# A change to a kernel

A Trainium2 kernel in raw Bass. Each change is traced through the code before it is run; then its result is given, and at the end why.

## The inputs

From the reference program:

~~~python
D_MODEL = 1024
BATCH = 1
SEQ = 512
DEPTH = 2
MIX_WIDTH = 2 * D_MODEL
RET_WIDTH = MIX_WIDTH // 4
SSD_WIDTH = MIX_WIDTH // 2
FOX_WIDTH = MIX_WIDTH // 4
RET_HEAD_DIM = 128
RET_HEADS = RET_WIDTH // RET_HEAD_DIM
SSD_HEAD_DIM = 64
SSD_HEADS = SSD_WIDTH // SSD_HEAD_DIM
SSD_GROUPS = 2
SSD_STATE = 128
CONV_K = 4
CONV_DIM = SSD_WIDTH + 2 * SSD_GROUPS * SSD_STATE
FOX_HEAD_DIM = 64
FOX_HEADS = FOX_WIDTH // FOX_HEAD_DIM
CHUNK = 128
Q_BLOCK = 128
ROPE_BASE = 10000.0
EPS = 1e-6
IN_SIZES = (RET_WIDTH, RET_WIDTH, RET_WIDTH, RET_WIDTH,
            CONV_DIM, SSD_HEADS, SSD_WIDTH,
            FOX_WIDTH, FOX_WIDTH, FOX_WIDTH, FOX_WIDTH,
            FOX_HEADS)
N_IN = sum(IN_SIZES)
IN_OFFSETS = tuple(int(v) for v in np.cumsum(IN_SIZES)[:-1])
HEAD_DIM = 64
N_A_LAYERS = DEPTH // 2
N_B_LAYERS = DEPTH - N_A_LAYERS
MEM_LEN = 256
MEM_HEADS = 4
MEM_W = MEM_HEADS * HEAD_DIM
RWKV_HEADS = (D_MODEL - MEM_W) // HEAD_DIM
RWKV_W = RWKV_HEADS * HEAD_DIM
def setup_inputs(seed=0):
    out = dict(first_inputs(seed))
    for name, value in second_inputs(seed + 1).items():
        if name != "x":
            out[name + "_2"] = value
    return out
def setup_inputs(seed=0):
    import zlib
    import numpy as np
    out = dict(_drawn_inputs(seed))
    spreads = {}
    factors = {'norm_g': 4.22,
     'conv_b': 5.12,
     'ssd_norm_g': 6.94,
     'b_forget': 2.754,
     'ffn_pre_norm_2': 4.432,
     'mix_norm_2': 3.249,
     'ffn_post_norm_2': 5.507,
     'mem_norm_2': 8.0,
     'mem_q_norm_2': 8.0,
     'mem_k_norm_2': 8.0,
     'a_w_up_2': 4.86,
     'a_a0_2': 3.374,
     'a_kk_scale_2': 56.28,
     'a_k_a_2': 5.947,
     'a_lnx_g_2': 36.013,
     'a_lnx_b_2': 64.0,
     'b_q_norm_2': 8.0,
     'kv_norm_2': 8.0,
     'kv_k_norm_2': 8.0,
     'rel_bias_2': 13.362}
    for name, (base, spread) in spreads.items():
        noise = np.random.default_rng([zlib.crc32(name.encode()), seed]).standard_normal(out[name].shape)
        drawn = base * np.exp(spread * noise) if base else spread * noise
        out[name] = __import__('jax').numpy.asarray(drawn.astype(out[name].dtype))
    for name, factor in factors.items():
        out[name] = (out[name] * factor).astype(out[name].dtype)
    return out
~~~

## The kernel

This version passes the check below. Parts that the changes do not touch are left out, as marked.

~~~python
from contextlib import ExitStack, contextmanager
import numpy as np
import concourse.bass as bass
from concourse import mybir
F32 = mybir.dt.float32
F32R = mybir.dt.float32r
U32 = mybir.dt.uint32
I32 = mybir.dt.int32
ALU = mybir.AluOpType
ACT = mybir.ActivationFunctionType
AX_X = mybir.AxisListType.X
P = 128
T = 512
NT = T // P
D = 1024
KD = D // P
DEPTH = 2
# ... lines 18 to 22 left out
SSD_HEADS, SSD_DIM = 16, 64
# ... lines 24 to 29 left out
DTF_F = 32
NDTF = 64
# ... lines 32 to 43 left out
DIL_HEADS = 4
# ... lines 45 to 59 left out
    at, out = 0, {}
# ... lines 61 to 88 left out
def const_tables():
    i = np.arange(P)
    row, col = i[:, None], i[None, :]
    pick = (row % NDTF == np.arange(NDTF)).astype(float)
# ... lines 93 to 116 left out
    at, where, arrays = 0, {}, []
# ... lines 118 to 149 left out
    def inc(self, k=1):
        self.total += k
        return self.handle, k
    def ge(self, n):
        return self.handle, self.base + n
    def so_far(self):
        return self.handle, self.total
class Share:
# ... lines 158 to 160 left out
    def inc(self, k=1):
        return self.handle, k
    def ge(self, n):
# ... lines 164 to 169 stand in the diff
def weave(programs):
    heads = [[next(p, None), n, p] for n, p in enumerate(programs)]
    while True:
        left = [h for h in heads if h[0] is not None]
# ... lines 174 to 178 left out
    def sp(self, sp):
        return ()
# ... lines 181 to 188 left out
class Core:
    def __init__(self, nc, ctx, dram):
        self.nc, self.dram, self.ctx = nc, dram, ctx
# ... lines 192 to 201 left out
        self.aux = [ctx.enter_context(nc.psum_tensor(f"aux{s}", [P, T], F32)) for s in range(4)]
# ... lines 203 to 213 left out
        self.at = at
# ... lines 215 to 217 left out
    def place(self, name, shape, kb, dtype=F32):
        return self.nc.alloc_sbuf_tensor_at(name, shape, dtype, offset=self.at + int(kb * 1024))
    def sb(self, name, shape, dtype=F32, ctx=None):
        return (ctx or self.ctx).enter_context(self.nc.sbuf_tensor(name, shape, dtype))
    def sig(self, name):
        if name not in self.signals:
            if self.spare:
                handle, total = self.spare.pop()
            else:
                handle, total = self.ctx.enter_context(self.nc.semaphore(name)), 0
# ... lines 228 to 233 left out
    def share(self, name, n):
        return Share(self.sig(name), n)
    def c(self, name, rows=P):
        at, n = CONST[name]
        return self.const[0:rows, at:at + n]
    def r(self, name):
        at, n = CONST[name]
        return self.rounded[:, at:at + n]
    def v(self, name, j=0, rows=P):
        at, _ = VEC[name]
        return self.vec[0:rows, at + j:at + j + 1]
    def vs(self, name):
        at, n = VEC[name]
# ... lines 247 to 279 left out
    def occupy(self, pe, bank, n=1):
# ... lines 281 to 283 left out
    def load_piece(self, sp, g):
        tensor, at, k = self.stream[g]
        dst = self.raw[g % RING][:, 0:k, :].rearrange("p k m -> p (k m)")
        sp.dma_start(dst, self.dram[tensor][at]).then_inc(self.weights_ready[g % RING].handle, 16)
# ... lines 288 to 304 left out
        self.n, self.ready, self.after, self.pause, self.late = n, ready, after, pause, late
        self.banks, self.step, self.release = banks, step, release
class Linear(Stage):
    def __init__(self, core, segments, at=0.0):
        self.core, self.tiles, self.taken, self.starts, self.banks = core, [], [], [], []
# ... lines 310 to 326 left out
        core.piece = g
    def freed_count(self, engine):
        done = self.core.freed[engine]
# ... lines 330 to 340 left out
    def sp(self, sp):
        def loads():
            core = self.core
            for s, u, g, k, start, end, _ in self.tiles:
                yield end + 2.0
                if g + AHEAD + RING < len(core.stream):
                    sp.wait_ge(core.split_done.handle, g + AHEAD + 1)
                    core.load_piece(sp, g + AHEAD + RING)
        return (loads(),)
# ... lines 350 to 404 left out
        self.core, self.tiles_before = core, tiles_before
# ... lines 406 to 435 left out
    def __init__(self, scale, then=None, after=None, factor=None):
        self.scale, self.then, self.after, self.factor = scale, then, after, factor
# ... lines 438 to 442 left out
        core, x = self.core, self.core.x
# ... lines 444 to 468 left out
class NextOperand:
    def __init__(self, core, gains, pairs, square_gains=(None,), squares=None):
        self.core, self.gains, self.pairs, self.square_gains = core, gains, pairs, square_gains
# ... lines 472 to 477 left out
        core, x = self.core, self.core.x
# ... lines 479 to 486 left out
        core, x = self.core, self.core.x
# ... lines 488 to 493 left out
    def sums(self, pool, j):
        core = self.core
        n = len(self.square_gains)
        for i in range(n):
            src = self.squares[2 * i + j % 2]
            pool.wait_ge(*self.squared.ge(n * j + i + 1))
            if j == 0:
                pool.tensor_copy(core.ss[i][:, :], src).then_inc(*self.summed.inc())
            else:
                pool.wait_ge(*self.summed.ge(n * (j - 1) + i + 1))
                pool.tensor_tensor(core.ss[i][:, :], core.ss[i][:, :], src, ALU.add).then_inc(*self.summed.inc())
# ... lines 505 to 509 left out
class Rstd(Stage):
    def __init__(self, core, at, summed, dst, bank=None, in_bank=False):
        self.core, self.start, self.summed, self.dst = core, at, summed, dst
        self.bank = bank or core.aux[0]
# ... lines 514 to 516 left out
        self.rooted, self.inverted, self.spread, self.made = (
            core.share("rstd_" + s, 1) for s in ("root", "inverse", "spread", "made"))
    def pe(self, pe):
        core, bank = self.core, self.bank
        def sums():
            yield self.start
            pe.wait_ge(*self.summed)
            for t in range(NT):
                mm = pe.matmul(bank[:, t:t + 1], self.src[:, t * P:(t + 1) * P], core.c("ones")[:, 0:1], start=True,
                               stop=True)
            mm.then_inc(*self.total.inc())
        def spreads():
            yield self.start + 2.6
            pe.wait_ge(*self.inverted.ge(1))
            for t in range(NT):
                mm = pe.matmul(bank[:, t * P:(t + 1) * P], column(core.norm_small[:, t:t + 1]), core.c("ident"),
                               start=True, stop=True)
            mm.then_inc(*self.spread.inc())
        return (spreads(),) if self.in_bank else (sums(), spreads())
    def act(self, act):
        core = self.core
# ... lines 538 to 544 left out
        core = self.core
# ... lines 546 to 555 left out
class TwoNorms(Stage):
    def __init__(self, core, at, summed, apply_at):
        self.core, self.start, self.summed, self.apply_at = core, at, summed, apply_at
        self.total, self.rooted, self.step, self.spread, self.made, self.applied = (
            core.share("rstd_" + s, n) for s, n in (("total", 1), ("root", 2), ("step", 5), ("spread", 2), ("made", 2),
                                                    ("applied", KD)))
    def pe(self, pe):
        core = self.core
        def sums():
            yield self.start
            pe.wait_ge(*self.summed)
            for i in range(2):
                for t in range(NT):
                    mm = pe.matmul(core.aux[0][:, i * NT + t:i * NT + t + 1], core.ss[i][:, t * P:(t + 1) * P],
                                   core.c("ones")[:, 0:1], start=True, stop=True)
            mm.then_inc(*self.total.inc())
        def spreads():
            yield self.start + 6.0
            pe.wait_ge(*self.step.ge(5))
            for i in range(2):
                for t in range(NT):
                    mm = pe.matmul(core.aux[i][:, t * P:(t + 1) * P],
                                   column(core.norm_small[:, 2 * i * NT + t:2 * i * NT + t + 1]), core.c("ident"),
                                   start=True, stop=True)
                mm.then_inc(*self.spread.inc())
        return sums(), spreads()
    def dve(self, dve):
        core = self.core
# ... lines 584 to 612 left out
        core = self.core
# ... lines 614 to 663 left out
    def __init__(self, core, op, ready, rstd, rstd_ready, then=None, last=None, after=None, late=NORM_LATE):
# ... lines 665 to 669 left out
        for kind, c in FF_ORDER:
# ... lines 671 to 682 left out
def column(ap, n=P):
    return bass.AP(ap.tensor, ap.offset, [list(ap.ap[0]), [0, n]])
class Startup(Stage):
    def __init__(self, core):
        self.core = core
# ... lines 688 to 691 left out
        self.step, self.rows = core.share("angle_step", 16), core.share("ones_row_made", 1)
# ... lines 693 to 698 left out
    def sp(self, sp):
        def loads():
# ... lines 701 to 710 left out
            for lo, hi in ((0, at), (at + n, CONST_ARRAY.shape[1])):
                if lo < hi:
                    sp.dma_start(core.const[:, lo:hi], core.dram["const"][:, lo:hi]).then_inc(*self.tables.inc(16))
# ... lines 714 to 725 left out
    def act(self, act):
        def work():
            core = self.core
            yield 0.5
            act.dma_start(core.x[:, KD // 2:KD, :], core.dram["x"][:, KD // 2:KD, :]).then_inc(*self.x_loaded[1].inc(16))
# ... lines 731 to 754 left out
    def pe(self, pe):
        def sums():
            for i, j in enumerate(LANDING):
                yield 3.1 + 0.1 * i
                if i == 0:
                    pe.wait_ge(*self.ones.ge(16))
                pe.wait_ge(*self.squared.ge(i + 1))
                for t in range(NT):
                    mm = pe.matmul(self.core.aux[0][:, t:t + 1], self.core.squares[:, j, t * P:(t + 1) * P],
                                   self.core.c("ones")[:, 0:1], start=(i == 0 and t == 0),
                                   stop=(i == KD - 1 and t == NT - 1), skip_group_check=True)
            mm.then_inc(*self.summed.inc())
            yield 9.5
            pe.wait_ge(*self.vec.ge(16))
            yield 13.0
            for i in range(4):
                pe.matmul(self.core.aux[1][:, :], self.core.c("ones"), self.core.x[:, i, :], start=True, stop=True)
            yield 21.0
            pe.wait_ge(*self.tables.ge(self.n_tables))
        return (sums(),)
    def dve(self, dve):
        def angles():
            core = self.core
            ang, k, n = core.ang, core.ang_k, 0
            def step(ins):
                nonlocal n
                n += 1
                ins.then_inc(*self.step.inc())
                dve.wait_ge(*self.step.ge(n))
# ... lines 784 to 819 left out
class Modulation(Stage):
    def __init__(self, core, jobs, rows, slots, sums, cond, at, pace, issuer, apart=0.0):
        self.apart = apart
        self.core, self.jobs, self.slots, self.sums, self.cond = core, jobs, slots, sums, cond
# ... lines 824 to 828 left out
        self.landed = [core.share(f"ada_landed{i}", 16 * len(range(i, chunks, m))) for i in range(m)]
        self.stepped = core.share("ada_step", n * KD)
        self.summed, self.made = core.share("ada_summed", n), core.share("ada_made", 2 * n)
    def load(self, eng, c):
        job, part = divmod(c, self.parts)
        l, kind = self.jobs[job]
# ... lines 835 to 841 left out
        eng.dma_start(self.slots[c % m][:, :, :].rearrange("p k n -> p (k n)"),
                      self.core.dram["ada"][l * 3 + kind][:, first * D:(first + self.rows) * D]
                      ).then_inc(*self.landed[c % m].inc(16))
# ... lines 845 to 849 left out
    def sp(self, sp):
        return (self.loads(("sp", sp)),)
    def act(self, act):
        return (self.loads(("act", act)),)
    def dve(self, dve):
        def rows():
            m, core = len(self.slots), self.core
            for c in range(self.chunks):
# ... lines 858 to 862 left out
                if part == 0 and job >= len(self.sums):
                    dve.wait_ge(*self.summed.ge(job - len(self.sums) + 1))
                dve.wait_ge(*self.landed[c % m].ge(16 * (c // m + 1)))
                for i in range(self.rows):
                    k = part * self.rows + i
                    if k == 0:
                        ins = dve.tensor_scalar(out, self.slots[c % m][:, i, :], core.cond[:, 0:1], None, ALU.mult)
                    else:
                        dve.wait_ge(*self.stepped.ge(job * KD + k))
                        ins = dve.scalar_tensor_tensor(out=out, in0=self.slots[c % m][:, i, :],
                                                       scalar=core.cond[:, k:k + 1], in1=out, op0=ALU.mult,
                                                       op1=ALU.add)
                    ins.then_inc(*self.stepped.inc())
# ... lines 876 to 912 left out
class NormIn(Stage):
    def __init__(self, core, l, rstd_ready, mod_ready, at=0.0, shift_late=0.0):
        self.core, self.l, self.start, self.shift_late = core, l, at, shift_late
        self.rstd_ready, (self.scale_ready, self.shift_ready) = rstd_ready, mod_ready
        self.src, self.hi, self.lo = (core.share("norm_" + s, KD) for s in ("src", "hi", "lo"))
    def dve(self, dve):
        core = self.core
# ... lines 920 to 928 left out
        def lows():
            for j in range(KD):
                yield self.start + self.shift_late + 1.4 * j + 0.5
                dve.wait_ge(*self.hi.ge(j + 1))
                dve.scalar_tensor_tensor(out=core.op[1][:, j, :], in0=core.squares[:, j, :],
                                         scalar=core.mod[:, self.l, j:j + 1],
                                         in1=core.op[0][:, j, :].bitcast(F32), op0=ALU.add,
                                         op1=ALU.subtract).then_inc(*self.lo.inc())
# ... lines 937 to 952 left out
def at(buf, j, lo=0, hi=T):
    return buf[:, j, lo:hi]
class Convolution(Reader):
    def __init__(self, core, l, xbc, sums):
        self.core, self.l, self.xbc, self.sums = core, l, xbc, sums
        self.summed, self.done, self.tap = (core.share("conv_" + s, n) for s, n in (
            ("summed", NXBC), ("done", NXBC), ("tap", 2 * NXBC)))
# ... lines 960 to 963 left out
    def act(self, act, u, bank, end, done):
# ... lines 965 to 974 left out
        act.activation(self.xbc[:, j, CONV_K - 1:CONV_K - 1 + T], self.sums[:, u % 2, :], ACT.Silu
                       ).then_inc(*self.done.inc())
    def dve(self, dve, u, bank, end, done):
        j = self.tile(u)
        yield end + 2.4
        sums = self.sums[:, u % 2, :]
        dve.wait_ge(*self.free(u))
        for k in (2, 1, 0):
            if k < 2:
                dve.wait_ge(*self.tap.ge(2 * u + 2 - k))
            ins = dve.scalar_tensor_tensor(out=sums, in0=self.xbc[:, j, k:k + T], scalar=self.weight(k, j),
# ... lines 986 to 992 stand in the diff
        self.xbc = core.place("ssd_in", [P, NXBC, CONV_K - 1 + T], 0)
        self.out = self.xbc[:, :, CONV_K - 1:CONV_K - 1 + T]
# ... lines 995 to 1001 stand in the diff
        self.sums = core.place("conv_sums", [P, 2, T], X_AT + 8)
        self.xdt = core.squares[:, :, :].rearrange("p (b k) t -> p b (k t)", b=NT)
        self.cum = mixed[0:NDTF, 0:4, :]
        self.conv = Convolution(core, l, self.xbc, self.sums)
        self.units = [(pair, b) for pair in range(SSD_HEADS // 2) for b in range(NT)]
        n = len(self.units)
        self.bias_made, self.soft, self.z_made, self.exped, self.dt_ready, self.cum_made = (
            core.share("soft_" + s, k) for s, k in (("bias", 1), ("act", 1), ("z", 1), ("exp", 2), ("w", 1),
                                                    ("cum", NT + 1)))
# ... lines 1011 to 1018 stand in the diff
        core, mixed, banks = self.core, self.mixed, self.core.acc[0:2]
# ... lines 1020 to 1023 left out
    def times(self, linear, first, pace):
        self.t0, self.tx, self.tm, self.pace = (linear.starts[first], linear.starts[first + 1],
                                                linear.starts[first + 3], pace)
        self.first_tile = linear.freed_of(first)
    class SoftIn(Reader):
        def __init__(self, ssd):
            self.ssd = ssd
        def act(self, act, u, bank, end, done):
# ... lines 1032 to 1037 left out
            act.activation(s.w[0], bank[0:NDTF, :], ACT.Identity, scale=s.core.c("sign", NDTF),
                           bias=s.tiny[0:NDTF, 0:1]).then_inc(s.core.freed["act"].handle, 1)
    def act(self, act):
        core, (z, e, lw, d), tiny = self.core, self.w, self.tiny
        def soft():
            yield self.t0 + 4.5
            act.wait_ge(*self.bias_made.ge(1))
            act.activation(tiny[0:NDTF, 1:2], core.v(f"a_log{self.l}", 0, NDTF), ACT.Exp
                           ).then_inc(*self.soft.inc())
            yield self.t0 + 9.0
            act.wait_ge(*self.z_made.ge(1))
            act.activation(e, e, ACT.Exp, scale=-1.0).then_inc(*self.exped.inc())
            yield self.t0 + 13.0
            act.wait_ge(*self.dt_ready.ge(1))
            act.activation(lw, lw, ACT.Ln).then_inc(*self.exped.inc())
            yield self.t0 + 51.0
            act.wait_ge(*self.cum_made.ge(NT + 1))
# ... lines 1055 to 1069 stand in the diff
                yield self.pair_time(pair) + 3.0
                act.wait_ge(*self.gated.ge(pair + 1))
                act.activation(self.out[:, pair, :], self.mixed[:, SSD_T + pair, :], ACT.Square
                               ).then_inc(*self.squared.inc())
        return soft(), decays(), squares()
    def visit(self, u, lag=0.0):
        return self.tm + 2 * self.pace * (u // 2) + (u % 2) * lag
    def pair_time(self, pair):
        return self.visit(NT * pair + NT) + 0.6
    def dve(self, dve):
        core, (z, e, lw, d), tiny = self.core, self.w, self.tiny
        def soft():
            n = 0
            def step(ins):
                nonlocal n
                n += 1
                ins.then_inc(*self.step.inc())
                dve.wait_ge(*self.step.ge(n))
            yield self.t0 + 4.5
            step(dve.memset(self.xbc[:, :, 0:CONV_K - 1], 0.0))
            dve.tensor_tensor(tiny[0:NDTF, 0:1], core.v(f"dtf_b{self.l}", 0, NDTF), core.c("sign", NDTF),
                              ALU.mult).then_inc(*self.bias_made.inc())
            yield self.t0 + 8.0
            dve.wait_ge(*self.first_tile)
            dve.scalar_tensor_tensor(out=e, in0=z, scalar=-1.0, in1=z, op0=ALU.mult,
                                     op1=ALU.max).then_inc(*self.z_made.inc())
            yield self.t0 + 8.1
            step(dve.memset(self.cum, 0.0))
            dve.wait_ge(*self.soft.ge(1))
            step(dve.tensor_scalar(tiny[0:NDTF, 1:2], tiny[0:NDTF, 1:2], -1.0, None, ALU.mult))
            yield self.t0 + 12.0
            dve.wait_ge(*self.exped.ge(1))
            step(dve.tensor_scalar(lw, e, 1.0, None, ALU.add))
            dve.tensor_scalar(d, lw, -1.0, None, ALU.add).then_inc(*self.dt_ready.inc())
            yield self.t0 + 16.0
# ... lines 1105 to 1108 left out
            yield self.t0 + 20.0
            step(dve.reciprocal(d, d))
            yield self.t0 + 25.0
# ... lines 1112 to 1115 left out
            for b, at in enumerate((32.4, 38.0, 43.6, 43.6)):
                yield self.t0 + at
                dve.tensor_tensor_scan(self.cum[0:SSD_HEADS, b, b * P:T], ones16[:, b * P:T],
                                       d[0:SSD_HEADS, b * P:T], 0.0, ALU.mult, ALU.add
                                       ).then_inc(*self.cum_made.inc())
            yield self.t0 + 49.2
            dve.tensor_tensor_scan(self.cum[DTF_F:DTF_F + FOX_HEADS, 0, :],
                                   core.ones_row[DTF_F:DTF_F + FOX_HEADS, :],
                                   d[DTF_F:DTF_F + FOX_HEADS, :], 0.0, ALU.mult,
                                   ALU.add).then_inc(*self.cum_made.inc())
            yield self.t0 + 54.8
            dve.wait_ge(*self.cum_hi.ge(1))
            dve.tensor_tensor(core.cum[NDTF:P, :, :], self.cum, core.cum[0:NDTF, :, :].bitcast(F32),
                              ALU.subtract).then_inc(*self.cum_lo.inc())
        def prepared():
            yield self.t0 + 60.4
            dve.wait_ge(*self.made.ge(1))
            dve.tensor_copy(self.dt_tok[:, :, :].rearrange("p b c -> p (b c)"),
                            core.aux[0][:, 0:NT * NDTF]).then_inc(*self.kept.inc())
            dve.tensor_scalar(self.ncum[:, :, :].rearrange("p b c -> p (b c)"),
                              core.aux[0][:, NT * NDTF:2 * NT * NDTF], -1.0, None,
                              ALU.mult).then_inc(*self.kept.inc())
            for k in range(1, self.PREP):
                yield self.prep_time(k) + 1.5
                dve.wait_ge(*self.made.ge(k + 1))
                if k == 9:
                    dve.wait_ge(*self.kept.ge(2))
# ... lines 1143 to 1150 stand in the diff
                        self.xdt[:, b, g * T:(g + 1) * T].rearrange("p (h d) -> p h d", d=SSD_DIM),
                        bank[:, :].rearrange("p (h d) -> p h d", d=SSD_DIM),
                        rep(self.dt_tok[:, b, 8 * g:8 * g + 8], SSD_DIM), ALU.mult).then_inc(*self.kept.inc())
        def heads():
            cb, at = self.cb, self.CB_AT
            for u, (pair, b) in enumerate(self.units):
                n = T - b * P
                yield self.visit(u, 2.4) + 3.0
# ... lines 1159 to 1167 stand in the diff
                yield self.pair_time(pair) + 1.0
                dve.wait_ge(*self.done.ge(NT * pair + NT))
                dve.scalar_tensor_tensor(out=out[:, pair, :], in0=out[:, pair, :],
                                         scalar=core.v(f"d_skip{self.l}", pair), in1=core.acc[2 + pair % 2][:, :],
                                         op0=ALU.mult, op1=ALU.add).then_inc(*self.skipped.inc())
                dve.wait_ge(*self.skipped.ge(pair + 1))
# ... lines 1174 to 1179 stand in the diff
            for pair in range(8):
                yield self.pair_time(pair) + 4.0
                pool.wait_ge(*self.squared.ge(pair + 1))
                if pair == 0:
                    for count in self.sums_free:
                        pool.wait_ge(*count)
                    pool.tensor_copy(core.ss[0][:, :], self.out[:, pair, :]).then_inc(*self.summed.inc())
                else:
                    pool.wait_ge(*self.summed.ge(pair))
                    pool.tensor_tensor(core.ss[0][:, :], core.ss[0][:, :], self.out[:, pair, :], ALU.add
                                       ).then_inc(*self.summed.inc())
        return (sums(),)
    def prep_time(self, k):
        if k < 9:
            return max(self.t0 + 61.0, self.tx + 34.0) + 1.8 * (k - 1)
        return max(self.t0 + 76.0 + 7.2 * ((k - 9) // NT), self.tx + 5.6 * (8 + 4 * ((k - 9) // NT)) + 10.0) + 1.8 * ((k - 9) % NT)
    def pe(self, pe):
        core, (z, e, lw, d) = self.core, self.w
        def prepare():
            ident = core.c("ident", NDTF)[:, 0:NDTF]
            yield self.t0 + 57.0
            for count in self.after:
                pe.wait_ge(*count)
            pe.wait_ge(*self.cum_made.ge(NT + 1))
# ... lines 1204 to 1208 left out
            for k in range(1, self.PREP):
# ... lines 1210 to 1219 left out
                else:
# ... lines 1221 to 1223 left out
                    for j in range(4):
# ... lines 1225 to 1245 stand in the diff
                if b == 0 and pair < len(self.banks_free):
                    pe.wait_ge(*self.banks_free[pair])
                if b == 0 and pair >= 2:
                    pe.wait_ge(*self.skipped.ge(pair - 1))
                pe.wait_ge(*self.weighted.ge(u + 1))
# ... lines 1251 to 1260 stand in the diff
        n = len(srcs)
        self.hi, self.lo = core.share("split_tile_hi", n), core.share("split_tile_lo", n)
    def act(self, act):
        def highs():
            for j, src in enumerate(self.srcs):
# ... lines 1266 to 1268 left out
                act.activation(self.pair[0][:, j, :], src, ACT.Identity, scale=self.gain(j) if self.gain else 1.0
                               ).then_inc(*self.hi.inc())
        return (highs(),)
    def dve(self, dve):
        def lows():
            for j, src in enumerate(self.srcs):
# ... lines 1275 to 1277 left out
                if self.gain:
                    ins = dve.scalar_tensor_tensor(out=self.pair[1][:, j, :], in0=src, scalar=self.gain(j),
                                                   in1=hi, op0=ALU.mult, op1=ALU.subtract)
                else:
                    ins = dve.tensor_tensor(self.pair[1][:, j, :], src, hi, ALU.subtract)
                ins.then_inc(*self.lo.inc())
# ... lines 1284 to 1288 left out
class Attention(Stage):
    at, ready = None, ()
    def __init__(self, core, units, banks, probs, probs_t, small):
        self.core, self.units, self.probs, self.probs_t, self.small = core, units, probs, probs_t, small
        self.score_banks, self.turn_banks, self.out_banks = banks
        n = len(units)
        self.scored, self.maxed, self.exped, self.turned, self.copied, self.summed, self.kept, self.inverted = (
            core.share("att_" + s, n) for s in ("scored", "maxed", "exped", "turned", "copied", "summed", "kept",
                                                "inverted"))
# ... lines 1298 to 1304 left out
        core, units, probs = self.core, self.units, self.probs
# ... lines 1306 to 1342 left out
    def act(self, act):
        def exps():
# ... lines 1345 to 1393 left out
        self.core, self.units, self.banks, self.body = core, units, banks, body
# ... lines 1395 to 1423 left out
        self.core, self.ssd, self.mixed, self.gate_free = core, ssd, mixed, gate_free
# ... lines 1425 to 1430 left out
        self.heads = FoxHeads(core, self.q, self.k, v_tok, mixed)
        self.gates = Gates(core, [mixed[:, FOX_T + j, :] for j in range(4)])
    def segments(self, step):
        core, ssd, banks = self.core, self.ssd, self.core.acc[0:2]
# ... lines 1435 to 1445 left out
        self.heads.start, self.heads.pace = start + 9.0, pace
        self.heads.ready = [self.turn_v.done(), ssd.skipped.ge(8)]
# ... lines 1448 to 1450 left out
        self.heads.gated_by = self.gates.made
# ... lines 1452 to 1455 left out
class FoxHeads(Stage):
    def __init__(self, core, q, k, v_tok, mixed):
        self.core, self.q, self.k, self.v_tok, self.mixed = core, q, k, v_tok, mixed
# ... lines 1459 to 1461 left out
        self.units = [(j, t) for j in range(FOX_HEADS // 2) for t in range(NT)]
# ... lines 1463 to 1471 left out
    def pe(self, pe):
        core = self.core
        half = (slice(0, HD), slice(HD, P))
        def scores():
            for u, (j, t) in enumerate(self.units):
# ... lines 1477 to 1481 left out
                    pe.wait_ge(*self.exped.ge(2 * u))
                for e in range(2):
                    pe.matmul(core.aux[e][:, 0:n], self.q[half[e], j, t * P:n], self.k[half[e], j, 0:n], start=True,
                              stop=False, skip_group_check=True)
                for e in range(2):
                    unpick = core.r("unpick")[:, DTF_F + 2 * j + e:DTF_F + 2 * j + e + 1]
                    bank = core.aux[e]
                    pe.matmul(bank[:, 0:n], column(unpick), core.cum[:, 0, 0:n], start=False, stop=False,
                              skip_group_check=True)
                    pe.matmul(bank[:, t * P:n], core.r("r_ident"), core.r("r_neg_q"), start=False, stop=True,
                              skip_group_check=True).then_inc(*self.scored.inc())
# ... lines 1493 to 1517 left out
    def act(self, act):
        core = self.core
        def exps():
# ... lines 1521 to 1542 left out
        core, small = self.core, self.small
# ... lines 1544 to 1579 left out
class Ret(Stage):
    def __init__(self, core, mixed):
        self.core, self.mixed = core, mixed
# ... lines 1583 to 1593 left out
        self.units = [(h, jt) for h in range(RET_HEADS) for jt in range(NT)]
        n = len(self.units)
        self.scored, self.weighted, self.summed = (core.share("ret_" + s, n) for s in (
            "scored", "weighted", "summed"))
# ... lines 1598 to 1605 left out
        core, banks = self.core, self.core.acc[0:2]
# ... lines 1607 to 1624 left out
    def sp(self, sp):
        def load():
            yield self.start
            sp.wait_ge(*self.fox.done())
            sp.dma_start(self.decay[:, :, :], self.core.dram["decay"]).then_inc(*self.loaded.inc(16))
        return (load(),)
    def pe(self, pe):
        core, qk = self.core, self.qk
# ... lines 1633 to 1642 left out
        def scores():
            for u, (h, jt) in enumerate(self.units):
# ... lines 1645 to 1647 left out
                if u >= 2:
                    pe.wait_ge(*self.weighted.ge(u - 1))
                pe.matmul(core.aux[u % 2][:, 0:T - jt * P], qk[:, RET_HEADS + h, jt * P:(jt + 1) * P],
                          qk[:, h, jt * P:T], start=True, stop=True).then_inc(*self.scored.inc())
        def values():
            for u, (h, jt) in enumerate(self.units):
# ... lines 1654 to 1656 left out
                pe.wait_ge(*self.weighted.ge(u + 1))
# ... lines 1658 to 1672 left out
        def spreads():
            for h in range(RET_HEADS):
                yield self.norm_time(h) + 6.0
                pe.wait_ge(*self.inverted.ge(h + 1))
                for t in range(NT):
                    mm = pe.matmul(core.aux[2 + h % 2][:, t * P:(t + 1) * P],
                                   column(core.sums[:, NT * h + t:NT * h + t + 1]), core.c("ident"), start=True,
                                   stop=True)
                mm.then_inc(*self.spread.inc())
# ... lines 1682 to 1684 left out
    def act(self, act):
        core = self.core
# ... lines 1687 to 1695 left out
        def roots():
            for h in range(RET_HEADS):
# ... lines 1698 to 1700 left out
                act.activation(core.roots[:, columns], core.sums[:, columns], ACT.Sqrt).then_inc(*self.rooted.inc())
# ... lines 1702 to 1714 left out
    def dve(self, dve):
        core, qk = self.core, self.qk
# ... lines 1717 to 1728 left out
        def weights():
            for u, (h, jt) in enumerate(self.units):
# ... lines 1731 to 1737 left out
                dve.tensor_tensor(self.w[:, u % 2, 0:n], core.aux[u % 2][:, 0:n], self.decay[:, h, 0:n],
                                  ALU.mult).then_inc(*self.weighted.inc())
        def norm(h):
# ... lines 1741 to 1748 left out
            dve.reciprocal(core.sums[:, columns], core.roots[:, columns]).then_inc(*self.inverted.inc())
            yield self.norm_time(h) + 7.4
            dve.wait_ge(*self.spread.ge(h + 1))
# ... lines 1752 to 1759 left out
        self.core, self.src = core, src
        self.loaded = core.share("x_back", 16)
    def sp(self, sp):
        def load():
            yield self.start
            for count in self.free:
                sp.wait_ge(*count)
            sp.dma_start(self.core.x[:, :, :], self.src).then_inc(*self.loaded.inc(16))
        return (load(),)
class Store(Stage):
    def __init__(self, core, dst, freed, at, name, wait):
        self.core, self.dst, self.freed, self.start, self.wait = core, dst, freed, at, wait
        self.stored = core.share(name, 16 * KD)
    def sp(self, sp):
        def stores():
            core = self.core
            for j in range(KD):
                yield self.start + 5.6 * (j + 1) + 1.0
                sp.wait_ge(*self.freed[j])
                sp.dma_start(self.dst[:, j, :], core.x[:, j, :]).then_inc(*self.stored.inc(16))
            if self.wait:
                sp.wait_ge(*self.stored.ge(16 * KD))
        return (stores(),)
# ... lines 1783 to 1820 left out
class Rwkv(Stage):
# ... lines 1822 to 1834 left out
        self.core, self.shifted = core, shifted
# ... lines 1836 to 1983 left out
    def sp(self, sp):
        def load():
            yield self.start - 4.0
            sp.wait_ge(self.core.tile_done.handle, self.linear.first + sum(
                s.count for s in self.linear.segments[:self.segment]) + 1)
            sp.dma_start(self.lora[:, :, :].rearrange("p k m -> p (k m)"), self.core.dram["lora"]
                         ).then_inc(*self.loaded.inc(16))
            sp.dma_start(self.gate_up[:, :], self.core.dram["gate_up"]).then_inc(*self.loaded.inc(16))
        return (load(),)
# ... lines 1993 to 2199 left out
    def act(self, act):
# ... lines 2201 to 2267 left out
        def unpacks(m):
            X, full = self.x_blocks(m), self.X[m % 2]
            for e in range(2):
# ... lines 2271 to 2276 left out
                for i, rows in enumerate((slice(0, HD), slice(HD, P))):
                    ins = act.activation(self.diagonals_of(full[e], i), self.blocks(X[e])[rows, :, :], ACT.Copy)
# ... lines 2279 to 2308 left out
        def step(ins):
            nonlocal steps
            steps += 1
            ins.then_inc(*self.step.inc())
            dve.wait_ge(*self.step.ge(steps))
# ... lines 2314 to 2652 left out
        def spreads():
            for h in range(DIL * DIL_HEADS):
                yield self.start + 5.0 + 4.0 * h
                if h == 0:
                    pe.wait_ge(*self.loaded.ge(32))
                if h >= 2:
                    pe.wait_ge(*self.kept.ge(h - 1))
                pe.matmul(self.core.aux[2 + h % 2][:, 0:NREL], column(self.table[:, h:h + 1]),
                          self.buckets[:, h // DIL_HEADS, :], start=True, stop=True).then_inc(*self.spread.inc())
# ... lines 2662 to 2716 left out
        def sums():
            for j, g, i, src, n in self.tiles():
                yield self.at[j] + 1.5
                if g and i == 0:
                    pe.wait_ge(*self.rooted.ge(g))
                pe.wait_ge(*self.squared.ge(j + 1))
                pe.matmul(self.sums[0:2 * n, :], core.c("window")[:, 4 - 2 * i:4 - 2 * i + 2 * n], self.square[j % 2],
                          start=(i == 0), stop=(i == n - 1), skip_group_check=True).then_inc(*self.summed.inc())
        def spreads():
            for j, g, i, src, n in self.tiles():
                yield self.at[j - i + n - 1] + 8.4 + 2.0 * i
                if i == 0:
                    pe.wait_ge(*self.inverted.ge(g + 1))
                if j:
                    pe.wait_ge(*self.made.ge(j))
                for e in range(2):
                    mm = pe.matmul(self.spread[e * HD:(e + 1) * HD, :],
                                   column(core.c("ident")[0:2 * n, 2 * i + e:2 * i + e + 1], HD),
                                   self.factor[0:2 * n, :], start=True, stop=True)
                mm.then_inc(*self.spreaded.inc())
# ... lines 2737 to 2750 left out
class PairAttention(Stage):
# ... lines 2752 to 2826 left out
    def act(self, act):
        def exps():
# ... lines 2829 to 2921 left out
class LateAttention(Stage):
    Q_ORDER, MEM_PACE = (6, 7, 0, 2, 4, 1, 3, 5), 10.0
    def __init__(self, core, bias, eps):
# ... lines 2925 to 2961 left out
        for j in range(2):
            for g in range(DIL):
                tile = 2 * g + j
                for t in range(NT):
# ... lines 2966 to 2968 left out
                    heads = [DIL_HEADS * g + 2 * j + e for e in range(2)]
# ... lines 2970 to 3087 left out
    def dve(self, dve):
# ... lines 3089 to 3097 left out
        def mix(j):
# ... lines 3099 to 3109 left out
            sums = [moved[:, :, 2:4], stats[:, j, 1, :, 2:4], stats[:, j, 2, :, 2:4]]
# ... lines 3111 to 3114 left out
            for g in range(DIL):
                ins = dve.tensor_tensor(less[:, g, :, :], best[:, :, :], tops[g], ALU.subtract)
# ... lines 3117 to 3119 left out
            for g in range(DIL):
                ins = dve.tensor_tensor(weight[:, g, :, :], less[:, g, :, :], sums[g], ALU.mult)
# ... lines 3122 to 3129 left out
            for g in range(DIL):
                ins = dve.tensor_tensor(weight[:, g, :, :], less[:, g, :, :], total[:, :, :], ALU.mult)
# ... lines 3132 to 3152 left out
    def scale(self, dve, j, g, weight):
# ... lines 3154 to 3162 left out
class MemPrep(Stage):
# ... lines 3164 to 3178 left out
    def sp(self, sp):
        def load():
            yield self.start - 8.0
            for count in self.raw_free:
                sp.wait_ge(*count)
            sp.dma_start(self.raw[:, :, :], self.core.dram["mem"]).then_inc(*self.landed.inc(16))
        return (load(),)
    def act(self, act):
        def work():
            core = self.core
            for j in range(KD):
# ... lines 3190 to 3197 left out
                for l in range(DEPTH):
                    act.activation(self.part(0, l, j), self.raw[:, j, :], ACT.Copy,
                                   scale=core.v(f"mem_g{l}", j)).then_inc(*self.hi.inc())
# ... lines 3201 to 3223 left out
    def pool(self, pool):
        def sums():
            for j in range(KD):
                yield self.start + self.PACE * j + 2.0
                pool.wait_ge(*self.squared.ge(j + 1))
                if j == 0:
                    pool.tensor_copy(self.sum(), self.square(j)).then_inc(*self.summed.inc())
                else:
                    pool.wait_ge(*self.summed.ge(j))
                    pool.tensor_tensor(self.sum(), self.sum(), self.square(j), ALU.add).then_inc(*self.summed.inc())
# ... lines 3234 to 3298 left out
def program(core):
# ... lines 3300 to 3428 left out
    stored = Store(core, core.dram["out"], core.freed_by[-KD:], linear.starts[-1], "out_stored", True)
# ... lines 3430 to 3547 left out
def kernel(**inputs):
# ... lines 3549 to 3568 left out
    dram = {n: nc.dram_tensor(f"in_{n}", v.shape, mybir.dt.from_np(v.dtype), kind="ExternalInput").ap()
            for n, v in arrays.items()}
# ... lines 3571 to 3576 stand in the diff
    out = run.results[0]["out"]
    return np.ascontiguousarray(out.transpose(1, 0, 2).reshape(D, T).T)[None]
~~~

## The check

Each version is built for the chip and then run in the instruction-level simulator with its race detector on. The run must end, and the outputs must be finite and agree with the reference within bounds. A version can fail by a data race, a semaphore race, a deadlock, NaN or inf, wrong values, a read of memory that it has not written, or a refusal by the build. The simulator fills memory that was never written with NaN and refuses most reads of bytes that still belong to an earlier tile. The race detector takes semaphore waits and drains, with what follows from them, as order. Queue order serves between TensorE's matmuls and transposes, except in the row-tile case below; on another engine it does not order a compute instruction's write after an earlier compute instruction's read, whatever the distance. It also counts as data races, when nothing orders them, two engines on one PSUM bank and 32-partition quadrant, reads included; two matmuls from different row tiles of one tiling mode into one bank and quadrant; and two Pool instructions in which different Q7 cores both read or both write the same 16 partitions, the cores being counted from each operand's start partition. A wait on an engine's compute instruction covers its earlier compute instructions. Most reads of SBUF or PSUM bytes last written under another tensor's name are refused, padding included.

## Change 1, to the kernel above

~~~diff
--- before.py
+++ after.py
@@ -164,6 +164,8 @@
         return self.handle, self.start + n
 def rep(ap, n):
     return bass.AP(ap.tensor, ap.offset, [*[list(d) for d in ap.ap], [0, n]])
+def spread_rows(ap):
+    return bass.AP(ap.tensor, ap.offset, [[0, P], *[list(d) for d in ap.ap]])
 def tiled(ap, n):
     first, *rest = [list(d) for d in ap.ap]
     return bass.AP(ap.tensor, ap.offset, [first, [0, n], *rest])
@@ -986,7 +988,7 @@
                                            in1=sums, op0=ALU.mult, op1=ALU.add)
             ins.then_inc(*(self.tap if k else self.summed).inc())
 class Ssd(Stage):
-    EX, PREP = 3, 17
+    PREP = 17
     CB_AT = [0, T, 2 * T - P, 3 * T - 3 * P]
     def __init__(self, core, l, mixed, spilled):
         self.core, self.l, self.mixed, self.spilled = core, l, mixed, spilled
@@ -995,7 +997,7 @@
         self.dt_tok = core.place("ssd_dt", [P, NT, NDTF], 24.25)
         self.ncum = core.place("ssd_ncum", [P, NT, NDTF], 25.25)
         self.tiny = core.place("ssd_tiny", [P, 4], 26.25)
-        self.ex = [core.place(f"ssd_ex{i}", [P, 2, T], kb) for i, kb in enumerate((32, 36, 26.5))]
+        self.ex = [core.place(f"ssd_ex{b}", [P, 2, T - b * P], kb) for b, kb in enumerate((32, 36, 26.5, 39))]
         self.cb = [core.place(f"ssd_cb{g}", [P, 4 * T - 6 * P], kb) for g, kb in enumerate((76, 81))]
         soft = core.place("ssd_soft", [P, 4, T], X_AT)
         self.w = [soft[0:NDTF, i, :] for i in range(4)]
@@ -1011,8 +1013,10 @@
         self.step, self.cum_hi, self.cum_lo = (core.share(s, k) for s, k in (
             ("soft_step", 11), ("cum_hi", 1), ("cum_lo", 1)))
         self.made, self.kept = core.share("prep_made", self.PREP), core.share("prep_kept", self.PREP + 1)
-        self.spread, self.exps = (core.share("ssd_" + s, 2 * n) for s in ("spread", "exp"))
+        self.exps = core.share("ssd_exp", 2 * n)
+        self.landed = [core.share(f"ssd_cum_landed{b}", 16 * (n // NT)) for b in range(NT)]
         self.weighted, self.done = (core.share("ssd_" + s, n) for s in ("weighted", "summed"))
+        self.stored = core.share("cum_stored", 16)
         self.skipped, self.gated, self.squared, self.summed = (core.share("ssd_" + s, 8) for s in (
             "skipped", "gated", "squared", "square_sum"))
     def segments(self, ready, pause):
@@ -1055,15 +1059,10 @@
             act.activation(core.cum[0:NDTF, :, :], self.cum, ACT.Copy).then_inc(*self.cum_hi.inc())
         def decays():
             for u, (pair, b) in enumerate(self.units):
-                n = T - b * P
                 for e in range(2):
                     yield self.visit(u, 2.4) + 1.4 + 0.7 * e
-                    if u >= self.EX and e == 0:
-                        act.wait_ge(*self.done.ge(u - self.EX + 1))
-                    if u == self.EX - 1 and e == 0 and self.banks_free:
-                        act.wait_ge(*self.banks_free[0])
-                    act.wait_ge(*self.spread.ge(2 * u + e + 1))
-                    act.activation(self.ex[u % self.EX][:, e, 0:n], core.aux[2 * (u % 2) + e][:, 0:n], ACT.Exp,
+                    act.wait_ge(*self.landed[b].ge(16 * (pair + 1)))
+                    act.activation(self.ex[b][:, e, :], self.ex[b][:, e, :], ACT.Exp,
                                    bias=self.ncum[:, b, 2 * pair + e:2 * pair + e + 1]).then_inc(*self.exps.inc())
         def squares():
             for pair in range(8):
@@ -1143,8 +1142,10 @@
                 bank, at = core.aux[k % 4], self.CB_AT
                 if k < 9:
                     g, b = divmod(k - 1, NT)
-                    dve.tensor_copy(self.cb[g][:, at[b]:at[b] + T - b * P], bank[:, 0:T - b * P]
-                                    ).then_inc(*self.kept.inc())
+                    ins = dve.tensor_tensor(self.cb[g][:, at[b]:at[b] + P], bank[:, 0:P], core.c("incl"), ALU.mult)
+                    if b < NT - 1:
+                        ins = dve.tensor_copy(self.cb[g][:, at[b] + P:at[b] + T - b * P], bank[:, P:T - b * P])
+                    ins.then_inc(*self.kept.inc())
                 else:
                     g, b = divmod(k - 9, NT)
                     dve.tensor_tensor(
@@ -1159,9 +1160,9 @@
                 dve.wait_ge(*self.exps.ge(2 * u + 2))
                 if u == 0:
                     dve.wait_ge(*self.kept.ge(self.PREP + 1))
-                ex = self.ex[u % self.EX][:, :, 0:n]
-                dve.tensor_tensor(ex, ex, tiled(cb[pair // 4][:, at[b]:at[b] + n], 2), ALU.mult
-                                  ).then_inc(*self.weighted.inc())
+                ex = self.ex[b][:, :, :]
+                dve.scalar_tensor_tensor(out=ex, in0=ex, scalar=1.0, in1=tiled(cb[pair // 4][:, at[b]:at[b] + n], 2),
+                                         op0=ALU.min, op1=ALU.mult).then_inc(*self.weighted.inc())
         def outputs():
             out, mixed = self.out, self.mixed
             for pair in range(8):
@@ -1174,6 +1175,26 @@
                 dve.tensor_tensor(mixed[:, SSD_T + pair, :], out[:, pair, :], mixed[:, SSD_T + pair, :],
                                   ALU.mult).then_inc(*self.gated.inc())
         return soft(), prepared(), heads(), outputs()
+    def sp(self, sp):
+        core, cum = self.core, self.core.dram["cum"][self.l]
+        def store():
+            yield self.t0 + 52.0
+            sp.wait_ge(*self.cum_made.ge(NT + 1))
+            sp.dma_start(cum, self.cum).then_inc(*self.stored.inc(16))
+        def spreads():
+            for u, (pair, b) in enumerate(self.units):
+                yield self.visit(u, 2.4) - 5.5
+                if u == 0:
+                    sp.wait_ge(*self.stored.ge(16))
+                    sp.wait_ge(*self.kept.ge(self.PREP + 1))
+                    sp.wait_ge(*self.cum_lo.ge(1))
+                if b == 2 and pair == 0 and self.banks_free:
+                    sp.wait_ge(*self.banks_free[0])
+                if u >= NT:
+                    sp.wait_ge(*self.done.ge(u - NT + 1))
+                sp.dma_start(self.ex[b][:, :, :], spread_rows(cum[2 * pair:2 * pair + 2, b, b * P:T])
+                             ).then_inc(*self.landed[b].inc(16))
+        return store(), spreads()
     def pool(self, pool):
         def sums():
             core = self.core
@@ -1225,21 +1246,6 @@
                         mm = pe.transpose(bank[:, j * P:(j + 1) * P],
                                           self.out[:, 4 * g + j, b * P:(b + 1) * P], core.c("ident"))
                 mm.then_inc(*self.made.inc())
-        def decays():
-            for u, (pair, b) in enumerate(self.units):
-                n = T - b * P
-                yield self.visit(u, 0.01)
-                if u == 0:
-                    pe.wait_ge(*self.kept.ge(self.PREP + 1))
-                    pe.wait_ge(*self.cum_lo.ge(1))
-                for e in range(2):
-                    if u >= 2:
-                        pe.wait_ge(*self.exps.ge(2 * (u - 2) + e + 1))
-                    h, bank = 2 * pair + e, core.aux[2 * (u % 2) + e]
-                    pe.matmul(bank[:, 0:n], column(core.r("pick")[:, h:h + 1]), core.cum[:, b, b * P:T],
-                              start=True, stop=False)
-                    pe.matmul(bank[:, 0:P], core.r("r_ident"), core.r("r_neg_k"), start=False, stop=True
-                              ).then_inc(*self.spread.inc())
         def heads():
             for u, (pair, b) in enumerate(self.units):
                 yield self.visit(u + 2, 0.01) - 0.03
@@ -1251,10 +1257,10 @@
                 for e in range(2):
                     h = 2 * pair + e
                     mm = pe.matmul(core.acc[2 + pair % 2][e * HD:(e + 1) * HD, b * P:T],
-                                   self.xdt[:, b, h * SSD_DIM:(h + 1) * SSD_DIM], self.ex[u % self.EX][:, e, 0:T - b * P],
+                                   self.xdt[:, b, h * SSD_DIM:(h + 1) * SSD_DIM], self.ex[b][:, e, :],
                                    start=(b == 0), stop=(b == NT - 1))
                 mm.then_inc(*self.done.inc())
-        return prepare(), decays(), heads()
+        return prepare(), heads()
 class Split(Stage):
     def __init__(self, core, srcs, gain, pair):
         self.core, self.srcs, self.gain, self.pair = core, srcs, gain, pair
@@ -3571,6 +3577,7 @@
     dram["out"] = nc.dram_tensor("out", (P, KD, T), F32, kind="ExternalOutput").ap()
     dram["skew"] = nc.dram_tensor("skew", (12, P, NREL), F32, kind="Internal").ap()
     dram["x_mid"] = nc.dram_tensor("x_mid", (P, KD, T), F32, kind="Internal").ap()
+    dram["cum"] = nc.dram_tensor("cum", (DEPTH, NDTF, NT, T), F32, kind="Internal").ap()
     dram["stream"] = stream
     build(nc, dram)
     run = run_bass_kernel_spmd(nc, [{f"in_{n}": v for n, v in arrays.items()}], core_ids=[0])
~~~

### Trace

1. Hunks in order.
- `spread_rows` is a new helper: a partition step of 0, count 128, in front of a DRAM pattern.
- `EX` is removed and `PREP` stays 17.
- `self.ex` goes from three [128,2,512] buffers to four shaped [128,2,512-128b].
- Semaphores: `ssd_spread` goes, four `ssd_cum_landed{b}` and `cum_stored` come.
- ACT `decays` now exponentiates in place in `ex[b]`.
- DVE `prepared` masks the first 128 columns of each cb block with `core.c("incl")`.
- DVE `heads` takes min with 1.0, then multiplies.
- New SP programs `store` and `spreads`.
- PE `decays` is removed, and `heads` reads `ex[b]`.
- New DRAM tensor `cum` (2,64,4,512).

2. Do the four buffers overlap? ex0 is 2·512·4 = 4096 B, at 32 to 36 KiB. ex1 is 2·384·4 = 3072 B, at 36 to 39. ex2 is 2048 B, at 26.5 to 28.5. ex3 is 1024 B, at 39 to 40. The old buffers covered 32 to 40 and 26.5 to 30.5, so the new ones lie inside them and are pairwise disjoint. `ssd_tiny` sits at 26.25 and takes 16 B, below 26.5. No new space is claimed.

3. Does `store` read complete data? DVE does `step(dve.memset(self.cum, 0.0))`, then four scans and a fifth, each incrementing `cum_made`. `sp.wait_ge(*self.cum_made.ge(NT + 1))` waits for 5, which covers all of them and the memset. The source is [64,4,512], the same shape as `dram["cum"][l]`, both F32. ACT's `cum_hi` copy and DVE's `cum_lo` only read `self.cum`, so nothing printed conflicts. Later writers of `mixed[:, 0:4]` are in omitted lines; writers placed after `skipped` are behind the store, through `stored`, `landed`, `exps`, `weighted` and `done`.

4. Is the DRAM read ordered after the DRAM write? The Trainium skill (DMA: Bandwidth & Descriptors) says the same queue does not order two DMAs and that the full completion count must be waited for. At u=0, `sp.wait_ge(*self.stored.ge(16))` does so; all later spreads follow that wait on SP.

5. Pattern shapes. u=0 has the slice `cum[0:2, 0, 0:512]`, giving [[0,128],[2048,2],[1,512]] against ex0 [128,2,512]. u=6 (pair 1, b=2) has rows 2:4 and columns 256:512, so [128,2,256]. u=31 (pair 7, b=3) has rows 14:16 and columns 384:512, so [128,2,128]. All equal their destinations. A source may repeat, and the last dimension is contiguous. DMA partitions come from dim 0 of ex, as required.

6. Semaphore counts on `landed[b]`. Each b gets 8 DMAs of 16, total 128 = `16 * (n // NT)` with n=32. ACT at pair p waits for 16(p+1). Can two DMAs on one handle be in flight, so that a count mixes? For u=4, SP first waits `done.ge(1)`, which is unit 0's matmul, itself behind `weighted` 1, `exps` 2 and `landed[0]` 16. For u=17 it waits `done.ge(14)`, unit 13, b=1, pair 3. For u=31 it waits `done.ge(28)`, unit 27. One transfer per handle at a time, so each intermediate value belongs to one DMA.

7. Overwriting ex. The DMA for u writes `ex[b]`, whose earlier accessors are ACT, DVE and PE of unit u-4. The wait `done.ge(u - NT + 1)` is PE completion of that unit and transitively covers the other two. ACT's two exps write different e halves, and DVE waits `exps.ge(2 * u + 2)`. PE waits `weighted.ge(u + 1)`. The chain has no gap.

8. First write into each slot. The old rule held ex2 by `banks_free[0]`; the SP version asks the same at `b == 2 and pair == 0`, before ex2's first DMA. ex0 and ex1 were formerly behind PE's wait on kept 18 and cum_lo; SP now waits for both. Kept 18 follows `made` 17, so it covers PE's work up to the last preparation. ex3 reaches the 39 to 40 KiB bytes and comes after the u=2 wait. The previous owners of 32 to 40 KiB are in omitted lines.

9. Waits lost with PE `decays`. PE no longer waits for kept 18 and cum_lo directly. `heads` reads `xdt`, written by DVE under `kept`; `weighted` 1 follows DVE's own `kept.ge(self.PREP + 1)`. Fox later reads `core.cum` on PE; SP waits `cum_lo` and only then issues the DMA that leads to `landed`, `exps` and `weighted`, so PE is ordered after both halves. ACT's bias reads `ncum`: again `landed` follows kept 18. The aux banks now have fewer users; DVE's last read of them is under `kept`, which PE's `weighted` wait covers.

10. The cb change. For b=0: `[0:128]` masked, `[128:512]` copied. b=1: `[512:640]` and `[640:896]`. b=2: `[896:1024]` and `[1024:1152]`. b=3: `[1152:1280]` only, since `b < NT - 1` is false. All 1280 columns are written. One increment per k, on the later instruction, so 2 + 16 = 18 stands. One PSUM input with one SBUF input is legal on VectorE. The definition and orientation of "incl" are in omitted lines; the needed one is key row ≤ query column.

11. Is the arithmetic unchanged? The old PE path added `r_neg_k` on the diagonal block before Exp. Now exp(cum[q]-cum[k]) is unmasked, and for q<k the argument is positive, summed over up to 127 steps. Could it become inf, and inf·0 NaN? `op0=ALU.min` with 1.0 acts first: min(inf,1)=1, and 1·0=0. For q≥k the true factor is at most 1, because cum falls, so the clamp removes only rounding. An inf may rest in ex between ACT and DVE; whether the simulator objects to that the Trainium skill does not say, and the check names the outputs. The row values are now full fp32 instead of hi plus lo, which is no loss.

12. Operands: `tiled(cb..., 2)` gives [128,2(step 0),n], matching ex[b] [128,2,n]. `n` is still bound in DVE's loop. A scalar_tensor_tensor with two SBUF inputs, both starting at partition 0, meets no quadrant problem. PE's moving operand `ex[b][:, e, :]` has 512-128b columns, equal to the output `b * P:T`.

13. Can SP block for ever? SP's u=4 is at tm+4·pace-5.5 and needs PE unit 0, at tm+2·pace-0.02. SP also carries weight loads, but each is issued AHEAD+RING pieces before use, so a stalled SP leaves loaded pieces for PE. The kept wait at tm-5.5 depends on conv tiles whose loads lie well earlier. u=2's `banks_free[0]` is also needed by PE at unit 0. No cycle shows in the printed lines; the value of pace is hidden.

14. Weighing: the riskiest access is the DMA overwrite of `ex[b]`, closed by `sp.wait_ge(*self.done.ge(u - NT + 1))`, with `stored.ge(16)` closing the DRAM round trip. What remains is an inf on the way in the masked triangle, the hidden "incl", and the earlier owners of 32 to 40 KiB. The forecast is that the version passes.

Verdict before the run: it passes the check (chance of passing: 72 in 100).

### Result

The version produced NaN or inf.

~~~text
NonfiniteError: dt.float32@ssd_ex0_86_set:[[1024, 128], [1, 512]]_acted has 4603 nonfinite elements, 7.02362060546875%
~~~

## Trying a fix

Step 11 left this open. `ssd_ex0` is `self.ex[0]`; `_acted` points to ACT's in-place `Exp`, whose 4603 nonfinite elements fit the q<k triangle (8128) of one 128x512 half. The clamp after `Exp` is too late: the exponent must be bounded before ACT.

~~~diff
--- before.py
+++ after.py
@@ -1015,4 +1015,5 @@
         self.made, self.kept = core.share("prep_made", self.PREP), core.share("prep_kept", self.PREP + 1)
         self.exps = core.share("ssd_exp", 2 * n)
+        self.clamped = core.share("ssd_clamped", n)
         self.landed = [core.share(f"ssd_cum_landed{b}", 16 * (n // NT)) for b in range(NT)]
         self.weighted, self.done = (core.share("ssd_" + s, n) for s in ("weighted", "summed"))
@@ -1062,5 +1063,5 @@
                 for e in range(2):
                     yield self.visit(u, 2.4) + 1.4 + 0.7 * e
-                    act.wait_ge(*self.landed[b].ge(16 * (pair + 1)))
+                    act.wait_ge(*self.clamped.ge(u + 1))
                     act.activation(self.ex[b][:, e, :], self.ex[b][:, e, :], ACT.Exp,
                                    bias=self.ncum[:, b, 2 * pair + e:2 * pair + e + 1]).then_inc(*self.exps.inc())
@@ -1153,4 +1154,11 @@
                         bank[:, :].rearrange("p (h d) -> p h d", d=SSD_DIM),
                         rep(self.dt_tok[:, b, 8 * g:8 * g + 8], SSD_DIM), ALU.mult).then_inc(*self.kept.inc())
+        def clamps():
+            for u, (pair, b) in enumerate(self.units):
+                yield self.visit(u, 2.4) + 1.3
+                dve.wait_ge(*self.landed[b].ge(16 * (pair + 1)))
+                block = self.ex[b][:, :, 0:P]
+                dve.scalar_tensor_tensor(out=block, in0=rep(self.ncum[:, b, 2 * pair:2 * pair + 2], P), scalar=-1.0,
+                                         in1=block, op0=ALU.mult, op1=ALU.min).then_inc(*self.clamped.inc())
         def heads():
             cb, at = self.cb, self.CB_AT
@@ -1175,5 +1183,5 @@
                 dve.tensor_tensor(mixed[:, SSD_T + pair, :], out[:, pair, :], mixed[:, SSD_T + pair, :],
                                   ALU.mult).then_inc(*self.gated.inc())
-        return soft(), prepared(), heads(), outputs()
+        return soft(), prepared(), clamps(), heads(), outputs()
     def sp(self, sp):
         core, cum = self.core, self.core.dram["cum"][self.l]
~~~

Each diagonal block becomes min(cum[q], cum[k]) before ACT adds -cum[k], so its exponent is at most 0; allowed pairs keep their value up to rounding. `clamped` counts 32 and carries the landed order to ACT. New risks are one more semaphore and the place of the DVE wait after `prepared`, which rests on hidden starts. A fault in the SP waits or the earlier owners of the buffers may still be hidden behind the first. Chance of passing: 77 in 100.

The patched version passed the check.

The run confirms the cure in the simulator; the patched version was not run on a chip. The diagonal exponents are bounded before `Exp`, so no inf is made. The DMA spreads and the absence of PE `decays` stay. Given up is ACT's direct start on `landed`: it now follows a DVE step for each unit. The columns past each diagonal block are not clamped: that cum keeps falling there, so that their exponents are at most 0, rests on left-out lines. Whether `ALU.min` with 1.0 in `heads` is still needed was not tested alone.

## Why change 1 failed

The deciding rule comes from the message: the simulator refuses a nonfinite result of an ACT activation such as this `Exp`, even one that a later instruction clamps or multiplies by zero. Before the change, the PE matmul of `r_ident` with `r_neg_k` likely drove the masked arguments down before `Exp`; the values of `r_neg_k` are in left-out lines.

On a chip (not run), min(inf, 1) = 1 times a masked 0 gives 0 by the code's arithmetic, so apparently only the checker objects.

The trace in hindsight. Step 11 asked the right question, "Could it become inf", and stopped at `op0=ALU.min`. It leaned on "the check names the outputs", as if only final outputs were screened, though the check also lists "NaN or inf" among the ways a version fails without tying it to the outputs. Step 14 listed the inf as a remaining risk and still forecast a pass.

The printed code gave the warning: the removed `core.r("r_neg_k")` matmul stood before `Exp`, and the new clamp at 1.0 matters for more than rounding only if `Exp` exceeds 1 in the masked triangle. Up to 127 steps of decay summed there make overflow a real prospect, although the magnitudes are not printed.

A small slip in step 13: PE's unit 0 in `heads` is at tm+2·pace-0.03, since `visit(2, 0.01)` adds no lag; nothing hangs on it. The buffer extents, the `landed` counts, the 18 `kept` increments and the DMA patterns recount correctly.

To carry over. When a change moves a causal mask from before an Exp to after it, work out the Exp's argument on the masked side and treat overflow there as a failure of this check, even if a later `min` or zero product removes it.
